# A change to a kernel

A Trainium2 kernel in raw Bass. Each change is traced through the code before it is run; then its result is given, and at the end why.

## The inputs

From the reference program:

~~~python
D_MODEL = 1024
BATCH = 1
SEQ = 512
DEPTH = 2
N_A_LAYERS = DEPTH // 2
N_B_LAYERS = DEPTH - N_A_LAYERS
S5_GROUP = 16
S5_GROUPS = D_MODEL // S5_GROUP
S5_STATE = 64
DT_MIN = 1e-3
DT_MAX = 1e-1
LAMBDA_RE_MAX = -1e-4
HEAD_DIM = 64
N_Q_HEADS = D_MODEL // HEAD_DIM
N_KV_HEADS = 4
Q_PER_KV = N_Q_HEADS // N_KV_HEADS
WINDOW = 128
BLOCK = 128
D_FF = 4 * D_MODEL
NORM_EPS = 1e-5
kernel_name = "yoco_s5_swa_sink_hybrid"
_drawn_inputs = setup_inputs
def setup_inputs(seed: int = 0) -> dict:
    key = jax.random.key(seed)
    ks = jax.random.split(key, 26)
    f32 = jnp.float32
    nrm = lambda k, shape, s: jax.random.normal(k, shape, f32) * s
    G, P, GC, D = S5_GROUPS, S5_STATE, S5_GROUP, D_MODEL
    HQ = N_Q_HEADS * HEAD_DIM
    HKV = N_KV_HEADS * HEAD_DIM
    x = jax.random.normal(ks[0], (BATCH, SEQ, D), f32)
    norm_mix = 1.0 + nrm(ks[1], (DEPTH, D), 0.02)
    norm_mlp = 1.0 + nrm(ks[2], (DEPTH, D), 0.02)
    norm_kv = 1.0 + nrm(ks[3], (D,), 0.02)
    norm_final = 1.0 + nrm(ks[4], (D,), 0.02)
    s5_a_re = -0.5 + nrm(ks[5], (N_A_LAYERS, G, P), 0.01)
    s5_a_im = (jnp.pi * jnp.arange(P, dtype=f32))[None, None, :] + nrm(ks[6], (N_A_LAYERS, G, P), 0.01)
    s5_log_dt = jax.random.uniform(ks[7], (N_A_LAYERS, G), f32, math.log(DT_MIN), math.log(DT_MAX))
    s5_b_re = nrm(ks[8], (N_A_LAYERS, G, P, GC), (2.0 * GC) ** -0.5)
    s5_b_im = nrm(ks[9], (N_A_LAYERS, G, P, GC), (2.0 * GC) ** -0.5)
    s5_c_re = nrm(ks[10], (N_A_LAYERS, G, GC, P), P ** -0.5)
    s5_c_im = nrm(ks[11], (N_A_LAYERS, G, GC, P), P ** -0.5)
    s5_d = nrm(ks[12], (N_A_LAYERS, D), 1.0)
    s5_w_glu = nrm(ks[13], (N_A_LAYERS, D, 2 * D), D ** -0.5)
    s5_b_glu = nrm(ks[14], (N_A_LAYERS, 2 * D), 0.01)
    w_kv = nrm(ks[15], (D, 2 * HKV), D ** -0.5)
    b_kv = nrm(ks[16], (2 * HKV,), 0.01)
    w_q = nrm(ks[17], (N_B_LAYERS, D, HQ), D ** -0.5)
    b_q = nrm(ks[18], (N_B_LAYERS, HQ), 0.01)
    sinks = nrm(ks[19], (N_B_LAYERS, N_Q_HEADS), 0.5)
    w_o = nrm(ks[20], (N_B_LAYERS, HQ, D), HQ ** -0.5)
    b_o = nrm(ks[21], (N_B_LAYERS, D), 0.01)
    w_mlp_in = nrm(ks[22], (DEPTH, D, D_FF), D ** -0.5)
    w_mlp_out = nrm(ks[23], (DEPTH, D_FF, D), D_FF ** -0.5)
    return {"x": x, "norm_mix": norm_mix, "norm_mlp": norm_mlp, "norm_kv": norm_kv,
            "norm_final": norm_final, "s5_a_re": s5_a_re, "s5_a_im": s5_a_im,
            "s5_log_dt": s5_log_dt, "s5_b_re": s5_b_re, "s5_b_im": s5_b_im,
            "s5_c_re": s5_c_re, "s5_c_im": s5_c_im, "s5_d": s5_d, "s5_w_glu": s5_w_glu,
            "s5_b_glu": s5_b_glu, "w_kv": w_kv, "b_kv": b_kv, "w_q": w_q, "b_q": b_q,
            "sinks": sinks, "w_o": w_o, "b_o": b_o, "w_mlp_in": w_mlp_in,
            "w_mlp_out": w_mlp_out}
def setup_inputs(seed=0):
    import zlib
    import numpy as np
    out = dict(_drawn_inputs(seed))
    spreads = {}
    factors = {'norm_mix': 6.371,
     'norm_kv': 8.0,
     'norm_final': 8.074,
     's5_a_re': 64.0,
     's5_b_glu': 8.0,
     'b_kv': 46.775,
     'b_q': 8.0,
     'sinks': 64.0,
     'b_o': 46.278}
    for name, (base, spread) in spreads.items():
        noise = np.random.default_rng([zlib.crc32(name.encode()), seed]).standard_normal(out[name].shape)
        drawn = base * np.exp(spread * noise) if base else spread * noise
        out[name] = __import__('jax').numpy.asarray(drawn.astype(out[name].dtype))
    for name, factor in factors.items():
        out[name] = (out[name] * factor).astype(out[name].dtype)
    return out
~~~

## The kernel

This version passes the check below. Parts that the changes do not touch are left out, as marked.

~~~python
from contextlib import ExitStack
import numpy as np
import concourse.bass as bass
from concourse import mybir
F32 = mybir.dt.float32
F32R = mybir.dt.float32r
ALU = mybir.AluOpType
ACT = mybir.ActivationFunctionType
AX = mybir.AxisListType
P = 128
D = 1024
L = 512
KT = D // P
FF = 4 * D
NB_FF = FF // D
EPS = 1e-5
J = 8
NK = L // J
C = 16
G = D // C
S = 64
GP = G // 2
OCT = 8
NO = G // OCT
OGP = OCT // 2
HD = 64
NQ = 16
NKV = 4
BLK = 128
NBLK = L // BLK
QUADS = 4
LAM_MAX = -1e-4
U_GLU = 0
U_MLP = (U_GLU + 2 * KT, U_GLU + 2 * KT + 2 * NB_FF * KT + 4 + 2 * KT)
U_KV = U_MLP[0] + 2 * NB_FF * KT
U_Q = U_KV + 4
U_O = U_Q + KT
NU = U_MLP[1] + 2 * NB_FF * KT
assert U_O + KT == U_MLP[1] and U_GLU == 0
PRM = {}
# ... lines 41 to 43 left out
    PRM[_name] = (_at, _at + _n)
    _at += _n
N_PRM = _at
N_LAM = PRM["log_dt"][1]
NPOW = (J + 1) + J
CST = {}
_at = 0
for _name, _n in (("pow", NPOW), ("chunk", NK), ("keep", NK), ("same_step", P), ("ident", P), ("ones", P)):
    CST[_name] = (_at, _at + _n)
    _at += _n
N_CST = _at
COL = {}
_at = 0
for _name, _n in (("b_val", KT), ("b_gate", KT), ("g_mlp0", KT), ("g_kv", KT), ("g_q", KT), ("g_mlp1", KT),
                  ("g_out", KT), ("b_k", 2), ("b_q", KT), ("b_o", KT), ("b_v", NKV * HD), ("sink", NQ)):
    COL[_name] = (_at, _at + _n)
    _at += _n
N_COL = _at
H_MLP = (KT, KT + NB_FF * KT + KT)
H_O = KT + NB_FF * KT
SETUP_EXP, SETUP_PH, SETUP_POW, SETUP_MS = 4, 10, 25, 46
STAT_A = (1, 3, 4, 5)
TWO_PI = 6.283185
PI_ = 3.1415925
ROUND = 1.5 * 2.0 ** 23
def build(nc, panels, xu_d, x_d, prm_d, ddiag_d, cst_d, mask_d, col_d, out_d):
    ctx = ExitStack()
    with ctx:
        y_dram = nc.dram_tensor("y_scratch", (G, C, J, NK), F32, kind="Internal").ap()
        def sb(name, shape, dt=F32, where=ctx):
            return where.enter_context(nc.sbuf_tensor(name, shape, dt))
        def sem(name):
            return ctx.enter_context(nc.semaphore(name))
        h = sb("h", [P, KT, L])
        raw = sb("raw", [P, 2, D])
        early = ExitStack()
        w_tmp = sb("w_tmp", [P, 4, OGP, J + 1, C], where=early)
        early.close()
        w_hi = sb("w_hi", [P, 4, D], F32R)
        w_lo = sb("w_lo", [P, 4, D], F32R)
        cst = sb("cst", [P, N_CST])
        col = sb("col", [P, N_COL])
        acc = sb("acc", [P, L])
        rstd = sb("rstd", [P, L])
        rcol = sb("rcol", [P, NBLK])
        stat = sb("stat", [P, L])
        scol = sb("scol", [P, NBLK])
        gate_sb = sb("gate_sb", [P, 2])
        t1 = sb("t1", [P, L])
        t2 = sb("t2", [P, 2, L])
        s5 = ExitStack()
        prm = sb("prm", [P, N_PRM], where=s5)
        ddiag = sb("ddiag", [C, 2, GP, C], where=s5)
        small = sb("small", [P, 16, GP], where=s5)
        ph = sb("ph", [P, GP, NPOW], where=s5)
        mag = sb("mag", [P, GP, NPOW], where=s5)
        rnd = sb("rnd", [P, GP, NPOW], where=s5)
# ... lines 101 to 112 left out
        p_ri = sb("p_ri", [P, 2, 2, OGP, J, C], where=s5)
        u_sb = sb("u_sb", [P, 2, OCT, NK], where=s5)
        w_ri = sb("w_ri", [P, 2, 2, OGP, J + 1, C], where=s5)
        v_ri = sb("v_ri", [P, 2, 2, OGP, P], where=s5)
        k_out = sb("k_out", [C, 2, OGP, P], where=s5)
        toep = sb("toep", [P, 2, 2, OGP, P], where=s5)
        decay = sb("decay", [P, 2, 2, OGP, NK], where=s5)
        rc = sb("rc", [P, 2, OGP, NK], where=s5)
        rs = sb("rs", [P, 2, OGP, NK], where=s5)
        rb = sb("rb", [P, 2, OGP, NK], where=s5)
        st = sb("st", [P, 2, 2, OGP, NK + 1], where=s5)
        y_sb = sb("y_sb", [P, 2, OCT * NK], where=s5)
        xy = sb("xy", [P, G, NK], where=s5)
        s5.close()
        hid = sb("hid", [P, 2, 2, KT, L], F32R)
# ... lines 128 to 138 left out
        s_sb = sb("s_sb", [P, 2, 4, 2 * BLK], where=over)
        mask = sb("mask", [P, NBLK, 2 * BLK], where=over)
        mx = sb("mx", [P, 2, 4], where=over)
        negm = sb("negm", [P, 2, 4], where=over)
        sm = sb("sm", [P, 2, 4], where=over)
        es = sb("es", [P, 2, 4], where=over)
        den = sb("den", [P, 2, 4], where=over)
        rden = sb("rden", [P, 2, 4], where=over)
        over.close()
        ps = ctx.enter_context(nc.psum_tensor("ps", [P, 8, 512], F32))
        s_lam, s_prm, s_cst, s_h, s_col, s_mask, s_dd = (sem(n) for n in (
            "lam_in", "prm_in", "cst_in", "h_in", "col_in", "mask_in", "ddiag_in"))
        s_xu = [sem(f"xu_in{c}") for c in range(4)]
        raw_in = [sem("raw_in0"), sem("raw_in1")]
        w_hi_done, w_split = sem("w_hi_done"), sem("w_split")
        unit_done, bank_free = sem("unit_done"), sem("bank_free")
        setup_v, setup_a = sem("setup_v"), sem("setup_a")
        frame_v, frame_a = sem("frame_v"), sem("frame_a")
        sq_ready, sq_used = sem("sq_ready"), sem("sq_used")
        zeroed, passed = sem("zeroed"), sem("passed")
        p_step, p_done = sem("p_step"), sem("p_done")
        u_step, u_done, u_copied = sem("u_step"), sem("u_done"), sem("u_copied")
        w_step, w_done = sem("w_step"), sem("w_done")
        t_mm, k_mm, b_mm, y_mm = sem("t_mm"), sem("k_mm"), sem("b_mm"), sem("y_mm")
        v_evac, k_evac, k_diag = sem("v_evac"), sem("k_evac"), sem("k_diag")
        b_read, rot, st_done = sem("b_read"), sem("rot"), sem("st_done")
        t_in = [sem("toep_in0"), sem("toep_in1")]
        gelu_done = sem("gelu_done")
        y_out = [sem("y_out0"), sem("y_out1")]
        y_back = [sem("y_back0"), sem("y_back1")]
        y_hi, y_lo = sem("y_hi"), sem("y_lo")
        sig_done, glu_val = sem("sig_done"), sem("glu_val")
        h_added, sq_tmp, sq_acc = sem("h_added"), sem("sq_tmp"), sem("sq_acc")
        n_hi, n_lo = sem("n_hi"), sem("n_lo")
        stat_mm, stat_v, stat_a = sem("stat_mm"), sem("stat_v"), sem("stat_a")
        stat_col_mm, stat_c = sem("stat_col_mm"), sem("stat_c")
        hid_t, hid_sq, hid_hi, hid_lo = sem("hid_t"), sem("hid_sq"), sem("hid_hi"), sem("hid_lo")
        kv_tmp, kv_done, pads = sem("kv_tmp"), sem("kv_done"), sem("pads")
        q_tmp, q_done = sem("q_tmp"), sem("q_done")
        q_staged, s_mm, s_masked, m_step = sem("q_staged"), sem("s_mm"), sem("s_masked"), sem("m_step")
        p_exp, es_done, den_done, rden_done = sem("p_exp"), sem("es_done"), sem("den_done"), sem("rden_done")
        pt_mm, pt_v, pt_a = sem("pt_mm"), sem("pt_v"), sem("pt_a")
        o_mm, o_norm, ot_mm, ot_hi, ot_lo = sem("o_mm"), sem("o_norm"), sem("ot_mm"), sem("ot_hi"), sem("ot_lo")
        out_t, out_s = sem("out_tile"), sem("out_stored")
        def wait(eng, s, value):
            if not (isinstance(value, int) and value <= 0):
                eng.wait_ge(s, value)
        def C_(name):
            a, b = CST[name]
            return cst[:, a:b]
        def COLS(name):
            a, b = COL[name]
            return col[:, a:b]
        def PR(name):
            a, b = PRM[name]
            return prm[:, a:b]
        def octets(eng, stages, frame=None, frame_end=None, late=None):
            if frame:
                frame(0)
            if frame_end:
                frame_end(0)
            for o in range(-1, 2):
                for stage, lag in stages:
                    if 0 <= o - lag:
                        stage(o - lag, (o - lag) % 2)
                if frame and o == -1:
                    frame(1)
                if frame_end and o == -1:
                    frame_end(1)
            with eng.Fori(1, NO // 2 - 1) as i:
                if frame:
                    frame(i + 1)
                for s in range(2):
                    for stage, lag in stages:
                        stage(2 * i + (s - lag), (s - lag) % 2)
                if frame_end:
                    frame_end(i + 1)
            for o in range(NO - 2, NO + 1):
                if o == NO and late:
                    late()
                for stage, lag in stages:
                    if o - lag < NO:
                        stage(o - lag, (o - lag) % 2)
        def swapped_first(ahead, here):
            def ahead_(o, q):
                if not (isinstance(o, int) and o == 1):
                    ahead(o, q)
            def here_(o, q):
                here(o, q)
                if isinstance(o, int) and o == 0:
                    ahead(1, 1)
            return [(ahead_, -1), (here_, 0)]
        ident, ones = C_("ident"), C_("ones")
        block = ctx.enter_context(nc.Block())
        @block.sync
        def _(sp):
            sp.dma_start(prm[:, 0:N_LAM], prm_d[:, 0:N_LAM]).then_inc(s_lam, 16)
            sp.dma_start(cst[:], cst_d).then_inc(s_cst, 16)
            for c in range(4):
                part = slice(2 * c * OCT, (2 * c + 2) * OCT)
                sp.dma_start(xy[:, part, :], xu_d[:, part, :]).then_inc(s_xu[c], 16)
            sp.dma_start(prm[:, N_LAM:], prm_d[:, N_LAM:]).then_inc(s_prm, 16)
            sp.dma_start(ddiag[:], ddiag_d).then_inc(s_dd, 16)
            sp.dma_start(col[:], col_d).then_inc(s_col, 16)
            for s in range(2):
                sp.dma_start(raw[:, s, :], panels[s]).then_inc(raw_in[s], 16)
            sp.dma_start(h[:], x_d).then_inc(s_h, 16)
            def toeplitz(o, q):
                wait(sp, k_diag, o + 1)
                wait(sp, zeroed, 3)
                for j in range(J):
                    sp.dma_start(toep[j * C:(j + 1) * C, q, :, :, j * C:].rearrange("p e g n -> p (e g) n"),
                                 k_out[:, :, :, 0:(J - j) * C].rearrange("p e g n -> p (e g) n")
                                 ).then_inc(t_in[q], 16)
            def turn(o, q):
                wait(sp, gelu_done, o + 1)
                for j in range(J):
                    sp.dma_start(y_dram[bass.ds(o * OCT, OCT), :, j, :].rearrange("g c k -> c g k"),
                                 y_sb[j * C:(j + 1) * C, q, :].rearrange("c (g k) -> c g k", g=OCT)
                                 ).then_inc(y_out[q], 16)
                wait(sp, y_out[q], 16 * J * (o // 2 + 1))
                sp.dma_start(xy[:, bass.ds(o * OCT, OCT), :].rearrange("p g k -> p (g k)"),
                             y_dram[bass.ds(o * OCT, OCT)].rearrange("g c j k -> (g c) (j k)")
                             ).then_inc(y_back[q], 16)
            def next_panels():
                for u in (2, 3):
                    wait(sp, w_split, u - 1)
                    sp.dma_start(raw[:, u % 2, :], panels[u]).then_inc(raw_in[u % 2], 16)
            octets(sp, [(toeplitz, 0), (turn, 1)], late=next_panels)
            wait(sp, y_lo, KT)
            sp.dma_start(mask[:], mask_d).then_inc(s_mask, 16)
            with sp.Fori(2, NU // 2) as i:
                for s in range(2):
                    sp.wait_ge(w_split, 2 * i + s - 1)
                    sp.sem_inc(passed, 1)
                    sp.wait_ge(unit_done, 2 * i + s - 3)
                    sp.sem_inc(passed, 1)
                    sp.dma_start(raw[:, s, :], panels[2 * i + s]).then_inc(raw_in[s], 16)
            for m in range(KT):
                wait(sp, out_t, m + 1)
                sp.dma_start(out_d[m], h[:, m, :]).then_inc(out_s, 16)
            sp.wait_ge(out_s, 16 * KT)
        @block.gpsimd
        def _(pool):
            def gate():
                nc.gpsimd.tensor_tensor(gate_sb[:, 0:1], gate_sb[:, 1:2], gate_sb[:, 1:2], ALU.mult)
            nc.gpsimd.memset(gate_sb[:], 0.0).then_inc(zeroed, 1)
            wait(pool, zeroed, 1)
            nc.gpsimd.memset(st[:], 0.0).then_inc(zeroed, 1)
            nc.gpsimd.memset(toep[:], 0.0).then_inc(zeroed, 1)
            def readout(o, q):
                c_re = prm[:, bass.ds(PRM["c_re"][0] + o * OGP * C, OGP * C)].rearrange(
                    "p (g c) -> p g c", c=C).unsqueeze(2).to_broadcast([P, OGP, J + 1, C])
                c_im = prm[:, bass.ds(PRM["c_im"][0] + o * OGP * C, OGP * C)].rearrange(
                    "p (g c) -> p g c", c=C).unsqueeze(2).to_broadcast([P, OGP, J + 1, C])
                def lam(table):
                    return table[:, bass.ds(o * OGP, OGP), 0:J + 1].unsqueeze(3).to_broadcast([P, OGP, J + 1, C])
# ... lines 296 to 299 left out
                pool.wait_ge(w_step, 4 * o + 4)
                wait(pool, y_mm, o - 1)
                gate()
                nc.gpsimd.tensor_tensor(w_ri[:, q], w_tmp[:, 0:3:2], w_tmp[:, 1:4:2], ALU.add).then_inc(w_done, 1)
                r8 = mag[:, bass.ds(o * OGP, OGP), J:J + 1].to_broadcast([P, OGP, NK])
                for ri in range(2):
                    ins = nc.gpsimd.tensor_tensor(decay[:, q, ri], r8,
                                                  C_("keep").unsqueeze(1).to_broadcast([P, OGP, NK]), ALU.mult)
                ins.then_inc(w_done, 1)
# ... lines 309 to 312 left out
            readout(0, 0)
            wait(pool, sq_ready, NO)
            for o in range(NO):
                part = xy[:, o * OCT:(o + 1) * OCT, :]
                nc.gpsimd.tensor_tensor(part, part, PR("g_in")[:, o * OCT:(o + 1) * OCT].unsqueeze(2).to_broadcast(
                    [P, OCT, NK]), ALU.mult).then_inc(u_step, 1)
            readout(1, 1)
            with pool.Fori(1, NO // 2) as i:
                readout(2 * i, 0)
                readout(2 * i + 1, 1)
            wait(pool, w_done, 2 * NO)
            with pool.Fori(0, NU // 4) as i:
                for s in range(4):
# ... lines 326 to 329 left out
                    pool.wait_ge(w_hi_done, 4 * i + s + 1)
                    nc.gpsimd.tensor_tensor(w_lo[:, s, :], raw[:, s % 2, :], w_hi[:, s, :].bitcast(F32),
                                            ALU.subtract).then_inc(w_split, 1)
        @block.scalar
        def _(a):
            act_fn = nc.scalar.activation
            wait(a, s_lam, 16)
            act_fn(small[:, 0], PR("log_dt"), ACT.Exp).then_inc(setup_a, 1)
            wait(a, setup_v, SETUP_EXP)
            act_fn(small[:, 4], small[:, 3], ACT.Tanh, scale=0.5).then_inc(setup_a, 1)
            act_fn(mag[:], mag[:], ACT.Exp).then_inc(setup_a, 1)
            wait(a, setup_v, SETUP_PH)
            act_fn(l_im[:], ph[:], ACT.Sin, scale=TWO_PI).then_inc(setup_a, 1)
            act_fn(l_re[:], ph[:], ACT.Sin, scale=PI_).then_inc(setup_a, 1)
            for o in range(NO):
                wait(a, s_xu[o // 2], 16)
                wait(a, sq_used, o - 1)
                act_fn(y_sb[:, o % 2, :], xy[:, o * OCT:(o + 1) * OCT, :].rearrange("p g k -> p (g k)"),
                       ACT.Square).then_inc(sq_ready, 1)
            wait(a, setup_v, SETUP_MS)
            act_fn(rstd_u[:, 0], rstd_u[:, 1], ACT.Sqrt).then_inc(setup_a, 1)
            def frame(c):
                wait(a, frame_v, 5 * c + 3)
                pairs = bass.ds(8 * c, 8)
                act_fn(sink_[:, pairs], phk[:], ACT.Sin, scale=TWO_PI).then_inc(frame_a, 1)
                act_fn(cosk[:, pairs], phk[:], ACT.Sin, scale=PI_).then_inc(frame_a, 1)
            def copy_u(o, q):
                wait(a, u_done, o + 1)
                wait(a, b_mm, o - 1)
                act_fn(u_sb[:, q].rearrange("p g k -> p (g k)"),
                       xy[:, bass.ds(o * OCT, OCT), :].rearrange("p g k -> p (g k)"), ACT.Copy).then_inc(u_copied, 1)
            def evacuate_v(o, q):
                wait(a, t_mm, o + 1)
                act_fn(v_ri[:, q].rearrange("p r g n -> p r (g n)"), ps[:, 0:2, :], ACT.Copy).then_inc(v_evac, 1)
            def evacuate_k(o, q):
                wait(a, k_mm, o + 1)
                wait(a, t_in[1 - q], 16 * J * ((o + 1) // 2))
                act_fn(k_out[:].rearrange("p e g n -> p e (g n)"), ps[0:C, 2:4, :], ACT.Copy).then_inc(k_evac, 1)
            def gelu(o, q):
                wait(a, y_mm, o + 1)
                wait(a, y_out[1 - q], 16 * J * ((o + 1) // 2))
                act_fn(y_sb[:, q, :].rearrange("p (g e k) -> p e g k", e=2, k=NK),
                       ps[:, 5:7, 0:OGP * NK].rearrange("p e (g k) -> p e g k", k=NK),
                       ACT.Gelu_apprx_tanh).then_inc(gelu_done, 1)
            octets(a, [(copy_u, -1), *swapped_first(evacuate_v, evacuate_k), (gelu, 1)], frame)
            for o in range(NO):
                wait(a, y_back[o % 2], 16 * (o // 2 + 1))
                act_fn(hid[:, 0, 0, o, :], xy[:, o * OCT:(o + 1) * OCT, :].rearrange("p g k -> p (g k)"),
                       ACT.Copy).then_inc(y_hi, 1)
            def norm_hi(added, m, outs):
                wait(a, h_added, added)
                for g, dst in outs:
                    act_fn(dst[:, 0, bass.ds(m, 1), :].rearrange("p a n -> p (a n)"),
                           h[:, bass.ds(m, 1), :].rearrange("p a n -> p (a n)"),
                           ACT.Copy, scale=col[:, bass.ds(COL[g][0] + m, 1)]).then_inc(n_hi, 1)
            def root(n):
                wait(a, stat_v, 2 * n + 2)
                act_fn(rstd[:], stat[:], ACT.Sqrt).then_inc(stat_a, 1)
            wait(a, s_h, 16)
            wait(a, s_col, 16)
            with a.Fori(0, KT // 2) as i:
                for e in range(2):
                    a.wait_ge(unit_done, 4 * i + 2 * e + 2)
                    act_fn(t2[:, e, :], ps[:, 2 * e + 1, :], ACT.Sigmoid,
                           bias=col[:, bass.ds(COL["b_gate"][0] + 2 * i + e, 1)]).then_inc(sig_done, 1)
                    norm_hi(2 * i + e + 1, 2 * i + e, [("g_mlp0", act)])
            def mlp(layer):
                n0 = H_MLP[layer]
                root(0 if layer == 0 else 2)
                def hidden(b, par):
                    for m in range(KT):
                        n = NB_FF * KT * layer + KT * b + m
                        a.wait_ge(hid_sq, n + 1)
                        act_fn(hid[:, par, 0, m, :], t2[:, m % 2, :], ACT.Copy).then_inc(hid_hi, 1)
                with a.Fori(0, NB_FF // 2) as i:
                    hidden(2 * i, 0)
# ... lines 406 to 411 left out
            wait(a, stat_c, 2)
            act_fn(rcol[:], scol[:], ACT.Sqrt).then_inc(stat_a, 1)
            def stage(n, u):
                q = u % 2
                Q = QUADS * n + u
                wait(a, q_done, KT)
                wait(a, pads, 1)
                wait(a, s_mm, Q - 1)
                for e in range(2):
                    r = slice(64 * e, 64 * e + 64)
                    act_fn(qstage[r, q, e:e + 3:2, :], qT[r, 2 * u:2 * u + 2, bass.ds(n * BLK, BLK)],
                           ACT.Copy, scale=HD ** -0.5).then_inc(q_staged, 1)
            def exps(n, u):
                q = u % 2
                Q = QUADS * n + u
                a.wait_ge(m_step, 4 * Q + 4)
                act_fn(es[:, q, :], sm[:, q, :], ACT.Exp).then_inc(es_done, 1)
                for i in range(4):
                    act_fn(s_sb[:, q, i, :], s_sb[:, q, i, :], ACT.Exp, bias=negm[:, q, i:i + 1],
                           accum_out=den[:, q, i:i + 1]).then_inc(p_exp, 1)
            def turned(n, u):
                q = u % 2
                Q = QUADS * n + u
                a.wait_ge(pt_mm, Q + 1)
                act_fn(pT[:, q, 0:2].rearrange("p i b n -> p (i b n)"), ps[:, 4, :], ACT.Copy).then_inc(pt_a, 1)
            def o_hi(n, u):
                q = u % 2
                Q = QUADS * n + u
                a.wait_ge(ot_mm, Q + 1)
                act_fn(hid[:, 0, 0, 2 * u:2 * u + 2, bass.ds(n * BLK, BLK)],
                       ps[:, 7, q * 256:q * 256 + 256].rearrange("p (t n) -> p t n", t=2),
                       ACT.Copy).then_inc(ot_hi, 1)
            skewed(a, [(turned, 2), (stage, -1), (o_hi, 3), (exps, 0)], lambda: stage(0, 0))
            with a.Fori(0, KT) as m:
# ... lines 446 to 449 left out
        def _(v):
            tt, ts, stt = nc.vector.tensor_tensor, nc.vector.tensor_scalar, nc.vector.scalar_tensor_tensor
            count = [0]
            def link(ins):
                count[0] += 1
                ins.then_inc(setup_v, 1)
                v.wait_ge(setup_v, count[0])
            def sm_(i):
                return small[:, i]
            def turns(dst, tmp):
                link(ts(tmp, dst, ROUND, ROUND, ALU.add, ALU.subtract))
                link(tt(dst, dst, tmp, ALU.subtract))
# ... lines 462 to 517 left out
            link(tt(x_im[:], x_im[:], tmp, ALU.add))
            wait(v, sq_used, NO)
            link(nc.vector.tensor_reduce(rstd_u[:, 0], ps[:, 7, :].rearrange("p (g k) -> p k g", k=NK), AX.X, ALU.add))
            link(ts(rstd_u[:, 0], rstd_u[:, 0], 1.0 / D, EPS, ALU.mult, ALU.add))
# ... lines 522 to 525 left out
            wait(v, s_prm, 16)
            def frame(c):
                pairs = bass.ds(8 * c, 8)
                wait(v, frame_a, 2 * c)
                tt(phk[:], small[:, 6, pairs].unsqueeze(2).to_broadcast([P, 8, NK]),
                   C_("chunk").unsqueeze(1).to_broadcast([P, 8, NK]), ALU.mult).then_inc(frame_v, 1)
                v.wait_ge(frame_v, 5 * c + 1)
                ts(phr[:], phk[:], ROUND, ROUND, ALU.add, ALU.subtract).then_inc(frame_v, 1)
                v.wait_ge(frame_v, 5 * c + 2)
                tt(phk[:], phk[:], phr[:], ALU.subtract).then_inc(frame_v, 1)
            def frame_end(c):
                pairs = bass.ds(8 * c, 8)
                v.wait_ge(frame_a, 2 * c + 2)
                tt(cosk[:, pairs], cosk[:, pairs], cosk[:, pairs], ALU.mult).then_inc(frame_v, 1)
                v.wait_ge(frame_v, 5 * c + 4)
                ts(cosk[:, pairs], cosk[:, pairs], -2.0, 1.0, ALU.mult, ALU.add).then_inc(frame_v, 1)
            def project(o, q):
                def b(name):
                    return prm[:, bass.ds(PRM[name][0] + o * OGP * C, OGP * C)].rearrange(
                        "p (g c) -> p g c", c=C).unsqueeze(2).to_broadcast([P, OGP, J, C])
                def x(table):
                    return table[:, bass.ds(o * OGP, OGP), :].unsqueeze(3).to_broadcast([P, OGP, J, C])
# ... lines 548 to 558 left out
            def inputs(o, q):
                wait(v, u_step, o + 1)
                part = xy[:, bass.ds(o * OCT, OCT), :]
                tt(part, part, rstd_u[:, 0].unsqueeze(1).to_broadcast([P, OCT, NK]), ALU.mult).then_inc(u_done, 1)
            def run_states(o, q):
                cos = cosk[:, bass.ds(o * OGP, OGP), :].rearrange("p g k -> p (g k)").unsqueeze(1).to_broadcast([P, 2, OGP * NK])
                sin = sink_[:, bass.ds(o * OGP, OGP), :].rearrange("p g k -> p (g k)").unsqueeze(1).to_broadcast([P, 2, OGP * NK])
                def flat(t):
                    return t.rearrange("p r g k -> p r (g k)")
# ... lines 568 to 570 left out
                wait(v, st_done, 2 * o)
                wait(v, b_mm, o + 1)
                tt(flat(rc[:]), b, cos, ALU.mult).then_inc(rot, 1)
                tt(flat(rs[:]), b, sin, ALU.mult).then_inc(b_read, 1)
# ... lines 575 to 588 left out
                wait(v, zeroed, 3)
                wait(v, y_mm, o - 1)
                tt(st[:, q, 0, :, 1:], rc[:, 0], rs[:, 1], ALU.subtract).then_inc(st_done, 1)
                tt(st[:, q, 1, :, 1:], rs[:, 0], rc[:, 1], ALU.add).then_inc(st_done, 1)
                wait(v, k_evac, o + 1)
                tt(k_out[:, :, :, 0:C], k_out[:, :, :, 0:C],
                   ddiag[:, :, bass.ds(o * OGP, OGP), :], ALU.add).then_inc(k_diag, 1)
            octets(v, [(inputs, -1), (project, -1), (run_states, 0)], frame, frame_end)
            for o in range(NO):
                wait(v, y_hi, o + 1)
                tt(hid[:, 0, 1, o, :], xy[:, o * OCT:(o + 1) * OCT, :].rearrange("p g k -> p (g k)"),
                   hid[:, 0, 0, o, :].bitcast(F32), ALU.subtract).then_inc(y_lo, 1)
            def tile(t, m):
                return t[:, bass.ds(m, 1), :].rearrange("p a n -> p (a n)")
            def normed(added, norm, n_base, m, outs):
                v.wait_ge(h_added, added)
                tt(t1[:], tile(h, m), tile(h, m), ALU.mult).then_inc(sq_tmp, 1)
                v.wait_ge(sq_tmp, norm * KT + m + 1)
                v.wait_ge(sq_acc, norm * (KT + 1) + m + 1)
                tt(acc[:], acc[:], t1[:], ALU.add).then_inc(sq_acc, 1)
                for i, (g, dst) in enumerate(outs):
                    v.wait_ge(n_hi, n_base + i + 1)
                    stt(tile(dst[:, 1], m), tile(h, m), col[:, bass.ds(COL[g][0] + m, 1)],
                        tile(dst[:, 0], m).bitcast(F32), ALU.mult, ALU.subtract).then_inc(n_lo, 1)
            def inverse(n, cols=False):
                wait(v, stat_mm, n + 1)
                if cols:
# ... lines 616 to 638 left out
            def mlp(layer):
# ... lines 640 to 642 left out
                def hidden(b, par):
                    for m in range(KT):
                        U = base + m + (0 if isinstance(b, int) and b == 0 else 2 * KT * b - KT)
                        n = NB_FF * KT * layer + KT * b + m
                        v.wait_ge(unit_done, U + 1)
                        stt(t1[:], ps[:, m % 4, :], 0.0, rstd[:], ALU.max, ALU.mult).then_inc(bank_free, 1)
                        v.wait_ge(bank_free, 4 + U + 1)
                        tt(t2[:, m % 2, :], t1[:], t1[:], ALU.mult).then_inc(hid_sq, 1)
                        v.wait_ge(hid_hi, n + 1)
                        tt(hid[:, par, 1, m, :], t2[:, m % 2, :], hid[:, par, 0, m, :].bitcast(F32),
                           ALU.subtract).then_inc(hid_lo, 1)
                def output(b, last):
                    U0 = base + 2 * KT * b + (KT if last else 2 * KT)
                    a0 = n0 + KT * b
                    with v.Fori(0, KT // 4) as i:
                        for s in range(4):
# ... lines 659 to 662 left out
                            v.wait_ge(bank_free, 4 + U0 + 1 + m)
                            v.sem_inc(h_added, 1)
                            if last and layer == 0:
                                normed(a0 + m + 1, 1, KT + 2 * m, m, [("g_kv", act), ("g_q", hid[:, 0])])
# ... lines 667 to 669 left out
                with v.Fori(0, NB_FF // 2 - 1) as i:
                    hidden(2 * i + 1, 1)
                    output(2 * i, False)
                    hidden(2 * i + 2, 0)
                    output(2 * i + 1, False)
                hidden(NB_FF - 1, 1)
                output(NB_FF - 2, False)
                output(NB_FF - 1, True)
            mlp(0)
            inverse(1, cols=True)
            wait(v, stat_a, STAT_A[1])
            nc.vector.memset(kT[:, :, 0:BLK], 0.0).then_inc(pads, 1)
# ... lines 682 to 688 left out
            for t in range(2):
# ... lines 690 to 694 left out
                v.wait_ge(kv_done, 2 + 4 * (t + 1))
                v.sem_inc(bank_free, 1)
            wait(v, kv_done, 10)
            nc.vector.memset(qstage[:], 0.0).then_inc(pads, 1)
# ... lines 699 to 707 left out
            def maxima(n, u):
                q = u % 2
                Q = QUADS * n + u
# ... lines 711 to 721 left out
            def denominators(n, u):
                q = u % 2
                Q = QUADS * n + u
                v.wait_ge(p_exp, 4 * Q + 4)
                tt(den[:, q], den[:, q], es[:, q], ALU.add).then_inc(den_done, 1)
                v.wait_ge(den_done, Q + 1)
                nc.vector.reciprocal(rden[:, q], den[:, q]).then_inc(rden_done, 1)
            def turned(n, u):
                q = u % 2
                Q = QUADS * n + u
                v.wait_ge(pt_mm, Q + 1)
                ts(pT[:, q, 2:4].rearrange("p i b n -> p (i b n)"), ps[:, 5, :], 1.0, None, ALU.mult).then_inc(pt_v, 1)
            def normalize(n, u):
                q = u % 2
                Q = QUADS * n + u
                v.wait_ge(o_mm, Q + 1)
                v.wait_ge(rden_done, Q + 1)
                tt(o_sb[:, q], ps[:, 6, q * 256:q * 256 + 256].rearrange("p (i d) -> p i d", d=HD),
                   rden[:, q].unsqueeze(2).to_broadcast([P, 4, HD]), ALU.mult).then_inc(o_norm, 1)
            def o_low(n, u):
                q = u % 2
                Q = QUADS * n + u
                v.wait_ge(ot_hi, Q + 1)
                tt(hid[:, 0, 1, 2 * u:2 * u + 2, bass.ds(n * BLK, BLK)],
                   ps[:, 7, q * 256:q * 256 + 256].rearrange("p (t n) -> p t n", t=2),
                   hid[:, 0, 0, 2 * u:2 * u + 2, bass.ds(n * BLK, BLK)].bitcast(F32),
                   ALU.subtract).then_inc(ot_lo, 1)
            skewed(v, [(turned, 2), (maxima, 0), (normalize, 2), (denominators, 1), (o_low, 3)])
            with v.Fori(0, KT // 4) as i:
                for s in range(4):
# ... lines 752 to 755 left out
                    v.wait_ge(bank_free, 4 + U_O + 1 + m)
                    v.sem_inc(h_added, 1)
                    normed(H_O + m + 1, 2, 3 * KT + m, m, [("g_mlp1", act)])
            mlp(1)
# ... lines 760 to 764 left out
        def _(pe):
            mm, turn = nc.tensor.matmul, nc.tensor.transpose
            wait(pe, s_cst, 16)
            for o in range(NO):
                wait(pe, sq_ready, o + 1)
                mm(ps[:, 7, :], C_("same_step"), y_sb[:, o % 2, :], start=(o == 0), stop=(o == NO - 1)
                   ).then_inc(sq_used, 1)
            def fold(o, q):
                wait(pe, p_done, o + 1)
                wait(pe, v_evac, o)
                for ri in range(2):
                    for g in range(OGP):
                        last = turn(ps[:, ri, g * P:(g + 1) * P], p_ri[:, q, ri, g].rearrange("p j c -> p (j c)"), ident)
                last.then_inc(t_mm, 1)
            def sums(o, q):
                wait(pe, v_evac, o + 1)
                wait(pe, u_copied, o + 1)
                wait(pe, b_read, o)
                for g in range(OGP):
                    for e in range(2):
                        for ri in range(2):
                            last = mm(ps[64 * e:64 * e + 64, 4, (ri * OGP + g) * NK:(ri * OGP + g + 1) * NK],
                                      v_ri[:, q, ri, g, 64 * e:64 * e + 64], u_sb[:, q, 2 * g + e, :],
                                      start=True, stop=True)
                last.then_inc(b_mm, 1)
            def lags(o, q):
                wait(pe, w_done, 2 * o + 1)
                wait(pe, k_evac, o)
                pe.sem_inc(passed, 1)
                for g in range(OGP):
                    for e in range(2):
                        r = slice(64 * e, 64 * e + 64)
                        for ri in range(2):
                            last = mm(ps[0:C, 2 + e, g * P:(g + 1) * P], p_ri[r, q, ri, g, J - 1, :],
                                      w_ri[r, q, ri, g, 0:J, :].rearrange("p j c -> p (j c)"),
                                      start=(ri == 0), stop=(ri == 1))
                last.then_inc(k_mm, 1)
            def outputs(o, q):
                wait(pe, t_in[q], 16 * J * (o // 2 + 1))
                wait(pe, st_done, 2 * o + 2)
                wait(pe, gelu_done, o)
                for g in range(OGP):
                    for e in range(2):
                        r = slice(64 * e, 64 * e + 64)
                        out = ps[:, 5 + e, g * NK:(g + 1) * NK]
                        mm(out, toep[:, q, e, g, :], xy[:, bass.ds(o * OCT + 2 * g + e, 1), :].rearrange("p g k -> p (g k)"), start=True, stop=False)
                        for ri in range(2):
                            last = mm(out, w_ri[r, q, ri, g, 1:J + 1, :].rearrange("p j c -> p (j c)"),
                                      st[r, q, ri, g, 0:NK], start=False, stop=(ri == 1))
                last.then_inc(y_mm, 1)
            octets(pe, [(sums, 0), *swapped_first(fold, lags), (outputs, 1)])
            def unit(U, s, x, ready=None):
                pe.wait_ge(w_split, U + 1)
                pe.wait_ge(bank_free, U + 1)
                for k in range(KT):
                    if ready is not None:
                        wait(pe, ready[0], ready[1] + ready[2] * k)
                    w = slice(k * P, (k + 1) * P)
                    mm(ps[:, s, :], w_hi[:, s, w], x[:, 0, k, :], start=(k == 0), stop=False)
                    mm(ps[:, s, :], w_hi[:, s, w], x[:, 1, k, :], start=False, stop=False)
                    last = mm(ps[:, s, :], w_lo[:, s, w], x[:, 0, k, :], start=False, stop=(k == KT - 1))
                last.then_inc(unit_done, 1)
            def units(n, U0, x, ready=None):
                with pe.Fori(0, n // 4) as i:
                    for s in range(4):
                        unit(U0 + 4 * i + s, s, x, ready)
            def stats(norm):
                wait(pe, sq_acc, (norm + 1) * (KT + 1))
                mm(ps[:, 7, :], ones, acc[:], start=True, stop=True).then_inc(stat_mm, 1)
            def mlp(layer):
                base = U_MLP[layer]
                n_lo0 = 0 if layer == 0 else 3 * KT
                for s in range(4):
                    unit(base + s, s, act, (n_lo, n_lo0 + 1, 1))
                    if s == 0:
                        stats(2 * layer)
                units(4, base + 4, act)
                def second(b, U0, par):
                    pe.wait_ge(hid_lo, NB_FF * KT * layer + KT * b + KT)
                    units(KT, U0, hid[:, par])
# ... lines 845 to 852 left out
            for pair in ((0, 1), (2, 3)):
                pe.wait_ge(w_split, pair[1] + 1)
                pe.wait_ge(bank_free, 4)
                for k in range(KT):
                    wait(pe, y_lo, k + 1)
                    w = slice(k * P, (k + 1) * P)
                    for s in pair:
                        mm(ps[:, s, :], w_hi[:, s, w], hid[:, 0, 0, k, :], start=(k == 0), stop=False)
                        mm(ps[:, s, :], w_hi[:, s, w], hid[:, 0, 1, k, :], start=False, stop=False)
                        last = mm(ps[:, s, :], w_lo[:, s, w], hid[:, 0, 0, k, :], start=False, stop=(k == KT - 1))
                        if k == KT - 1:
                            last.then_inc(unit_done, 1)
            units(2 * KT - 4, U_GLU + 4, hid[:, 0])
            mlp(0)
            for t in range(2):
                unit(U_KV + t, t, act, (n_lo, KT + 1, 2))
                if t == 0:
                    stats(1)
                    for n in range(NBLK):
                        last = mm(ps[:, 6, n:n + 1], acc[:, n * P:(n + 1) * P], ones[:, 0:1], start=True, stop=True)
                    last.then_inc(stat_col_mm, 1)
            for t in range(2):
# ... lines 875 to 877 left out
                for n in range(NBLK):
                    tok = slice(n * P, (n + 1) * P)
                    for k in range(KT):
                        w = slice(k * P, (k + 1) * P)
                        mm(ps[:, s, tok], act[:, 0, k, tok], w_hi[:, s, w], start=(k == 0), stop=False)
                        mm(ps[:, s, tok], act[:, 0, k, tok], w_lo[:, s, w], start=False, stop=False)
                        last = mm(ps[:, s, tok], act[:, 1, k, tok], w_hi[:, s, w], start=False, stop=(k == KT - 1))
                last.then_inc(unit_done, 1)
            units(KT, U_Q, hid[:, 0], (n_lo, KT + 2, 2))
            def scores(n, u):
                q = u % 2
                Q = QUADS * n + u
# ... lines 890 to 895 left out
                for i in range(4):
                    last = mm(ps[:, 2 * q + i // 2, (i % 2) * 2 * BLK:(i % 2 + 1) * 2 * BLK], qstage[:, q, i, :],
                              kT[:, u // 2, bass.ds(n * BLK, 2 * BLK)], start=True, stop=True)
                last.then_inc(s_mm, 1)
            def turn_p(n, u):
                q = u % 2
                Q = QUADS * n + u
                pe.wait_ge(p_exp, 4 * Q + 4)
                wait(pe, pt_a, Q)
                wait(pe, pt_v, Q)
                for i in range(4):
                    for b in range(2):
                        at = (i % 2) * 2 * BLK + b * BLK
                        last = turn(ps[:, 4 + i // 2, at:at + BLK], s_sb[:, q, i, b * BLK:(b + 1) * BLK], ident)
                last.then_inc(pt_mm, 1)
            def mix(n, u):
                q = u % 2
                Q = QUADS * n + u
# ... lines 914 to 916 left out
                for i in range(4):
                    kvh = 2 * (u // 2) + i % 2
                    for b in range(2):
                        last = mm(ps[:, 6, q * 256 + i * HD:q * 256 + (i + 1) * HD], pT[:, q, i, b, :],
                                  v_sb[:, bass.ds(n + b, 1), kvh * HD:(kvh + 1) * HD].rearrange("p a d -> p (a d)"),
                                  start=(b == 0), stop=(b == 1))
                last.then_inc(o_mm, 1)
            def turn_o(n, u):
                q = u % 2
                Q = QUADS * n + u
                pe.wait_ge(o_norm, Q + 1)
                wait(pe, ot_lo, Q)
                for t in range(2):
                    last = turn(ps[:, 7, q * 256 + t * P:q * 256 + (t + 1) * P],
                                o_sb[:, q, 2 * t:2 * t + 2, :].rearrange("p e d -> p (e d)"), ident)
                last.then_inc(ot_mm, 1)
            skewed(pe, [(scores, 0), (mix, 2), (turn_o, 3), (turn_p, 1)])
# ... lines 934 to 937 left out
def skewed(eng, stages, before=None):
    last = QUADS * NBLK
# ... lines 940 to 954 left out
def _feature_rows(a):
    return a.T.reshape(KT, P, L).transpose(1, 0, 2)
def _panels(w):
    n = w.shape[1] // P
    return w.reshape(KT, P, n, P).transpose(2, 1, 0, 3).reshape(n, P, KT * P)
def kernel(**inputs):
# ... lines 961 to 964 left out
    def states(a):
        a = a.reshape((GP, 2, S) + a.shape[2:])
        return np.moveaxis(a, 0, 2).reshape((P, GP) + a.shape[3:])
    def cols(a):
        return a.reshape(-1, P).T
    def rows(a):
        return np.broadcast_to(a, (P, a.size))
# ... lines 972 to 977 left out
    def mlp(layer):
        w_in = _panels(f["w_mlp_in"][layer])
        w_out = [_panels(f["w_mlp_out"][layer][b * D:(b + 1) * D]) for b in range(NB_FF)]
        order = [w_in[0:KT]]
        for b in range(1, NB_FF):
            order += [w_in[b * KT:(b + 1) * KT], w_out[b - 1]]
        order.append(w_out[NB_FF - 1])
        return [p for block in order for p in block]
# ... lines 986 to 1022 left out
    arrays = {k + "_in": np.ascontiguousarray(v) for k, v in arrays.items()}
    nc = bacc.Bacc("TRN2", target_bir_lowering=False, num_devices=1)
    aps = [nc.dram_tensor(k, v.shape, F32, kind="ExternalInput").ap() for k, v in arrays.items()]
    out = nc.dram_tensor("out", (KT, P, L), F32, kind="ExternalOutput").ap()
# ... lines 1027 to 1030 left out
~~~

## The check

Each version is built for the chip and then run in the instruction-level simulator with its race detector on. The run must end, and the outputs must be finite and agree with the reference within bounds. A version can fail by a data race, a semaphore race, a deadlock, NaN or inf, wrong values, a read of memory that it has not written, or a refusal by the build. The simulator fills memory that was never written with NaN and refuses most reads of bytes that still belong to an earlier tile. The race detector takes semaphore waits and drains, with what follows from them, as order. Queue order serves between TensorE's matmuls and transposes, except in the row-tile case below; on another engine it does not order a compute instruction's write after an earlier compute instruction's read, whatever the distance. It also counts as data races, when nothing orders them, two engines on one PSUM bank and 32-partition quadrant, reads included; two matmuls from different row tiles of one tiling mode into one bank and quadrant; and two Pool instructions in which different Q7 cores both read or both write the same 16 partitions, the cores being counted from each operand's start partition. A wait on an engine's compute instruction covers its earlier compute instructions. Most reads of SBUF or PSUM bytes last written under another tensor's name are refused, padding included.

## Change 1, to the kernel above

~~~diff
--- before.py
+++ after.py
@@ -69,7 +69,6 @@
 def build(nc, panels, xu_d, x_d, prm_d, ddiag_d, cst_d, mask_d, col_d, out_d):
     ctx = ExitStack()
     with ctx:
-        y_dram = nc.dram_tensor("y_scratch", (G, C, J, NK), F32, kind="Internal").ap()
         def sb(name, shape, dt=F32, where=ctx):
             return where.enter_context(nc.sbuf_tensor(name, shape, dt))
         def sem(name):
@@ -164,8 +163,7 @@
         b_read, rot, st_done = sem("b_read"), sem("rot"), sem("st_done")
         t_in = [sem("toep_in0"), sem("toep_in1")]
         gelu_done = sem("gelu_done")
-        y_out = [sem("y_out0"), sem("y_out1")]
-        y_back = [sem("y_back0"), sem("y_back1")]
+        y_evac, y_turned = sem("y_evac"), sem("y_turned")
         y_hi, y_lo = sem("y_hi"), sem("y_lo")
         sig_done, glu_val = sem("sig_done"), sem("glu_val")
         h_added, sq_tmp, sq_acc = sem("h_added"), sem("sq_tmp"), sem("sq_acc")
@@ -213,7 +211,7 @@
                         stage(2 * i + (s - lag), (s - lag) % 2)
                 if frame_end:
                     frame_end(i + 1)
-            for o in range(NO - 2, NO + 1):
+            for o in range(NO - 2, NO + 2):
                 if o == NO and late:
                     late()
                 for stage, lag in stages:
@@ -250,21 +248,11 @@
                     sp.dma_start(toep[j * C:(j + 1) * C, q, :, :, j * C:].rearrange("p e g n -> p (e g) n"),
                                  k_out[:, :, :, 0:(J - j) * C].rearrange("p e g n -> p (e g) n")
                                  ).then_inc(t_in[q], 16)
-            def turn(o, q):
-                wait(sp, gelu_done, o + 1)
-                for j in range(J):
-                    sp.dma_start(y_dram[bass.ds(o * OCT, OCT), :, j, :].rearrange("g c k -> c g k"),
-                                 y_sb[j * C:(j + 1) * C, q, :].rearrange("c (g k) -> c g k", g=OCT)
-                                 ).then_inc(y_out[q], 16)
-                wait(sp, y_out[q], 16 * J * (o // 2 + 1))
-                sp.dma_start(xy[:, bass.ds(o * OCT, OCT), :].rearrange("p g k -> p (g k)"),
-                             y_dram[bass.ds(o * OCT, OCT)].rearrange("g c j k -> (g c) (j k)")
-                             ).then_inc(y_back[q], 16)
             def next_panels():
                 for u in (2, 3):
                     wait(sp, w_split, u - 1)
                     sp.dma_start(raw[:, u % 2, :], panels[u]).then_inc(raw_in[u % 2], 16)
-            octets(sp, [(toeplitz, 0), (turn, 1)], late=next_panels)
+            octets(sp, [(toeplitz, 0)], late=next_panels)
             wait(sp, y_lo, KT)
             sp.dma_start(mask[:], mask_d).then_inc(s_mask, 16)
             with sp.Fori(2, NU // 2) as i:
@@ -355,7 +343,7 @@
                 act_fn(cosk[:, pairs], phk[:], ACT.Sin, scale=PI_).then_inc(frame_a, 1)
             def copy_u(o, q):
                 wait(a, u_done, o + 1)
-                wait(a, b_mm, o - 1)
+                wait(a, y_mm, o - 1)
                 act_fn(u_sb[:, q].rearrange("p g k -> p (g k)"),
                        xy[:, bass.ds(o * OCT, OCT), :].rearrange("p g k -> p (g k)"), ACT.Copy).then_inc(u_copied, 1)
             def evacuate_v(o, q):
@@ -365,15 +353,20 @@
                 wait(a, k_mm, o + 1)
                 wait(a, t_in[1 - q], 16 * J * ((o + 1) // 2))
                 act_fn(k_out[:].rearrange("p e g n -> p e (g n)"), ps[0:C, 2:4, :], ACT.Copy).then_inc(k_evac, 1)
+            y_rows = y_sb[0:NK].rearrange("p a n -> p (a n)")
+            def evacuate_y(o, q):
+                wait(a, y_mm, o + 1)
+                wait(a, y_turned, o)
+                act_fn(y_rows.rearrange("p (j g c) -> p g j c", j=J, g=OCT),
+                       ps[0:NK, 5:7, :].rearrange("p a (g j c) -> p (a g) j c", j=J, c=C), ACT.Copy).then_inc(y_evac, 1)
             def gelu(o, q):
-                wait(a, y_mm, o + 1)
-                wait(a, y_out[1 - q], 16 * J * ((o + 1) // 2))
-                act_fn(y_sb[:, q, :].rearrange("p (g e k) -> p e g k", e=2, k=NK),
-                       ps[:, 5:7, 0:OGP * NK].rearrange("p e (g k) -> p e g k", k=NK),
+                wait(a, y_turned, o + 1)
+                act_fn(xy[:, bass.ds(o * OCT, OCT), :].rearrange("p g k -> p (g k)"), ps[:, 7, :],
                        ACT.Gelu_apprx_tanh).then_inc(gelu_done, 1)
-            octets(a, [(copy_u, -1), *swapped_first(evacuate_v, evacuate_k), (gelu, 1)], frame)
+            ahead, here = swapped_first(evacuate_v, evacuate_k)
+            octets(a, [(copy_u, 0), (evacuate_y, 2), ahead, here, (gelu, 2)], frame)
             for o in range(NO):
-                wait(a, y_back[o % 2], 16 * (o // 2 + 1))
+                wait(a, gelu_done, o + 1)
                 act_fn(hid[:, 0, 0, o, :], xy[:, o * OCT:(o + 1) * OCT, :].rearrange("p g k -> p (g k)"),
                        ACT.Copy).then_inc(y_hi, 1)
             def norm_hi(added, m, outs):
@@ -802,17 +795,28 @@
             def outputs(o, q):
                 wait(pe, t_in[q], 16 * J * (o // 2 + 1))
                 wait(pe, st_done, 2 * o + 2)
-                wait(pe, gelu_done, o)
+                wait(pe, y_evac, o)
                 for g in range(OGP):
                     for e in range(2):
                         r = slice(64 * e, 64 * e + 64)
-                        out = ps[:, 5 + e, g * NK:(g + 1) * NK]
-                        mm(out, toep[:, q, e, g, :], xy[:, bass.ds(o * OCT + 2 * g + e, 1), :].rearrange("p g k -> p (g k)"), start=True, stop=False)
+                        gg = 2 * g + e
+                        out = ps[0:NK, 5 + gg // 4, (gg % 4) * P:(gg % 4 + 1) * P]
+                        mm(out, u_sb[:, q, gg, :], toep[:, q, e, g, :], start=True, stop=False)
                         for ri in range(2):
-                            last = mm(out, w_ri[r, q, ri, g, 1:J + 1, :].rearrange("p j c -> p (j c)"),
-                                      st[r, q, ri, g, 0:NK], start=False, stop=(ri == 1))
+                            last = mm(out, st[r, q, ri, g, 0:NK],
+                                      w_ri[r, q, ri, g, 1:J + 1, :].rearrange("p j c -> p (j c)"),
+                                      start=False, stop=(ri == 1))
                 last.then_inc(y_mm, 1)
-            octets(pe, [(sums, 0), *swapped_first(fold, lags), (outputs, 1)])
+            def turn_y(o, q):
+                wait(pe, y_evac, o + 1)
+                wait(pe, gelu_done, o)
+                pe.sem_inc(passed, 1)
+                for j in range(J):
+                    last = turn(ps[:, 7, j * NK:(j + 1) * NK],
+                                y_sb[0:NK].rearrange("p a n -> p (a n)")[:, j * P:(j + 1) * P], ident[0:NK, 0:NK])
+                last.then_inc(y_turned, 1)
+            ahead, here = swapped_first(fold, lags)
+            octets(pe, [ahead, (sums, 0), here, (turn_y, 2), (outputs, 1)])
             def unit(U, s, x, ready=None):
                 pe.wait_ge(w_split, U + 1)
                 pe.wait_ge(bank_free, U + 1)
~~~

### Trace

1. The diff in order.
   - `y_dram` is removed. `y_out[2]` and `y_back[2]` give way to `y_evac` and `y_turned`.
   - The `octets` epilogue runs to o = NO+1.
   - SP loses `turn`.
   - ACT: `copy_u` moves to lag 0 and waits `y_mm`. `evacuate_y` copies banks 5 and 6 to `y_sb[0:64]`. `gelu` copies bank 7 to `xy`. The `hid` copy waits `gelu_done`.
   - PE: `outputs` swaps operands, with out `[64,128]` in bank `5 + gg // 4`. `turn_y` transposes into bank 7. The stage order becomes fold, sums, lags, turn_y, outputs.

2. Trip counts, with NO = 8. A stage of lag 2 never runs in the prologue (o = -1..1). The Fori has i = 1, 2, so o = 2..5 gives stages 0..3. The epilogue o = 6..9 gives 4..7. Lag 1 gives 0 at o=1, 1..4 in the loop, then 5, 6, 7; at o=9 `o - lag < NO` rejects 8. Lag -1 ends with 7 at o=6. `late` still runs once, at o=8, after every `toeplitz`. Each stage runs exactly eight times.

3. Shapes of `outputs`. `u_sb[:, q, gg, :]` is [128,64] and `toep[:, q, e, g, :]` is [128,128], so out is [k, (j c)] = [64,128]. This is the transpose of the former product. `st[r,...,0:NK]` is [64,64] against `w_ri` [64,128], again the transpose. Eight groups of 128 fp32 fill 512 columns in each of banks 5 and 6, so no matmul crosses a bank. Each group closes before the next `start=True`. The Trainium skill's PSUM page says such a start clears bits but not data, so finished neighbours keep their values.

4. Layout. `evacuate_y` reads (a g), j, c with strides 128, 16, 1; the a stride of 512 equals 4·128, so the merge is regular. It writes (j g c), 1024 floats, the full free size of `y_sb`. `turn_y` takes columns j·128..j·128+127, indexed (g c), over 64 partitions and uses a 64×64 identity. The result is [128, 64] at bank 7 columns j·64. Partition (g c), free (j k), matches the removed DMA's "(g c) (j k)". GELU is elementwise, so applying it after the transpose gives the same values.

5. Is `u_sb` overwritten too early? Its readers are `sums(o-2)` and now `outputs(o-2)`. `copy_u(o)` has `wait(a, y_mm, o - 1)`, met only after `outputs(o-2)`; `sums(o-2)` lies earlier on PE and is covered. For o=2 the value is 1, after `outputs(0)`.

6. `y_sb`: `evacuate_y(o)` waits `y_turned >= o`, so the readers in `turn_y(o-1)` are done. The first one waits `y_mm >= 1`, which covers the setup matmuls that read `y_sb`. Bank 7: `turn_y(o)` waits `gelu_done >= o`. The setup reduce of bank 7 by VectorE precedes `inputs`, hence `u_done`, `u_copied` and then PE. Banks 5 and 6: `outputs(o)` waits `y_evac >= o`, so evacuation o-1 is over.

7. `gelu(o)` writes the xy octet that `copy_u(o)` read on the same ACT queue. The chain `u_copied`, `sums(o)`, `y_turned`, `wait(a, y_turned, o + 1)` orders it by semaphores. The matmul in `outputs` no longer reads `xy`. The later `hid` copy waits `gelu_done >= o+1`, and VectorE's read follows `y_hi`.

8. Does moving fold ahead of sums break `v_ri`? `fold(o+1)` waits `v_evac >= o+1`, so banks 0 and 1 are free. `evacuate_v(o+1)` overwrites the slot of o-1; its `t_mm` wait covers `sums(o-1)`, issued an iteration before. It closes.

9. Deadlock, middle trip o. ACT: copy_u(o) and evacuate_y(o-2) need outputs(o-2), and evacuate_y(o-2) needs turn_y(o-3); all lie in PE trip o-1. evacuate_v(o+1) needs fold(o+1), first in PE trip o. evacuate_k(o) needs lags(o), whose predecessor sums(o) needs copy_u(o), already issued, and `b_read >= o`. gelu(o-2) needs turn_y(o-2), which needs evacuate_y(o-2), already past, and gelu(o-3) of trip o-1. outputs(o-1) needs run_states(o-1) and its toeplitz DMA. On VectorE, project(o+1) comes after run_states(o-1), whose printed waits are `b_mm >= o`, `y_mm >= o-2` and `k_evac >= o`, all from trip o-1. Parts of project, run_states and readout are left out.
   - First trips: fold(0), then sums(0) with copy_u(0), lags(0), fold(1); here evacuate_v(1) follows evacuate_k(0) on ACT. No circle.
   - Last: o=8 has turn_y(6), outputs(7); o=9 has evacuate_y(7), turn_y(7), gelu(7).

10. `hid` overlays the S5 buffers. ACT reaches its first `hid` write after `y_turned >= 8`, so PE is finished with all of them. The mask DMA still waits `y_lo >= KT`. `toep[q]` is refilled only after `k_diag`, itself after `y_mm >= o-1`.

11. Row tiles. The state matmuls use rows 0:64 for e=0 and 64:128 for e=1. Formerly the banks were `5 + e`; now e=0 and e=1 of one g share bank `5 + gg // 4`, partitions 0:64. Is this two row tiles of one mode in one bank and quadrant? The issue order is: e=0 toep (K=128), two matmuls on rows 0:64, e=1 toep (K=128), two on rows 64:128, then the next g's toep. Each change of row tile has a full-row matmul into that same bank between. The check names row tiles of one tiling mode; a K=128 matmul is another mode and uses both halves of the rows. Queue order serves from the tile to the full matmul and from the full matmul to the next tile, so order follows through it. The Trainium skill's TensorE page also has matmuls starting and completing in program order. The Trainium skill does not spell out a chain through a full-row matmul, so this remains the weakest closure; a purely pairwise test would report B.

12. `passed` gains increments on PE, but no printed line waits on it. `turn_y` uses only row tile 0, so bank 7 sees no mixed tiles.

13. Every buffer exchange closes by a semaphore, and the algebra is preserved. The riskiest access is the e=1 state matmul in the bank that e=0 just wrote, closed by `mm(out, u_sb[:, q, gg, :], toep[:, q, e, g, :], start=True, stop=False)` standing between them. The forecast is a pass, with a data race as the main alternative.

Verdict before the run: it passes the check (chance of passing: 57 in 100).

### Result

The version failed with a data race.

~~~text
PsumBankConflict: PSUM bank conflict (core 0): PE WRITE(ps) and the earlier PE WRITE(ps) both use PSUM bank 5, partitions 0-31, and nothing orders them: the earlier instruction is PE instruction #99 and engine PE is only synchronized with PE instructions through #56. PSUM collision: two Tensor Engine matmuls from different row tiles (stationary operands at SBUF partitions 0 and 64, tiling mode 64x64) write the same PSUM bank quadrant (partitions 0-63 and 0-63) without ordering. The PE array runs different row tiles of one tiling mode concurrently; on trn2 this is NRT error 1004 (PSUM_COLLISION) at 4 or more fp32 columns per matmul and silently wrong sums at 1-2 columns.
Prior Instruction I-3932 :  PE Matmult out=[dt.float32@ps_set+2560:[[4096, 64], [1, 128]]] in=[dt.float32@w_ri_set+592:[[2304, 64], [1, 128]], dt.float32@st_set+260:[[1040, 64], [1, 64]]] start_tensor_calc=False stop_tensor_calc=True tile_size=(64, 64) tile_position=(0, 0) 
Current Instruction I-3934 :  PE Matmult out=[dt.float32@ps_set+2688:[[4096, 64], [1, 128]]] in=[dt.float32@w_ri_set+147472:[[2304, 64], [1, 128]], dt.float32@st_set+66560:[[1040, 64], [1, 64]]] start_tensor_calc=False stop_tensor_calc=False tile_size=(64, 64) tile_position=(64, 0) 
~~~

## Trying a fix

Step 11 raised this access but closed it wrongly. In `outputs(0)`, g=0, both `5 + gg // 4` values are 5. The prior write at `ps_set+2560` is the e=0 state matmul, tile position (0, 0); the current one at +2688 is e=1's, position (64, 0). Both use tiling mode 64x64, bank 5 and partitions 0-63. The K=128 toep matmul standing between supplies no order: PE is synchronized with itself only through #56, while the prior write is #99. The line `out = ps[0:NK, 5 + gg // 4, ...]` set this off. Each row tile needs its own bank, as the former `5 + e` gave; the evacuation must then interleave g and e. A semaphore between the row tiles would also do, but needs a wait at every change within a bank. `lags` already uses bank `2 + e`.

~~~diff
--- before.py
+++ after.py
@@ -358,6 +358,8 @@
                 wait(a, y_mm, o + 1)
                 wait(a, y_turned, o)
-                act_fn(y_rows.rearrange("p (j g c) -> p g j c", j=J, g=OCT),
-                       ps[0:NK, 5:7, :].rearrange("p a (g j c) -> p (a g) j c", j=J, c=C), ACT.Copy).then_inc(y_evac, 1)
+                for e in range(2):
+                    ins = act_fn(y_rows.rearrange("p (j g e c) -> p e g j c", j=J, e=2, c=C)[:, e],
+                                 ps[0:NK, 5 + e, :].rearrange("p (g j c) -> p g j c", j=J, c=C), ACT.Copy)
+                ins.then_inc(y_evac, 1)
             def gelu(o, q):
                 wait(a, y_turned, o + 1)
@@ -801,5 +803,5 @@
                         r = slice(64 * e, 64 * e + 64)
                         gg = 2 * g + e
-                        out = ps[0:NK, 5 + gg // 4, (gg % 4) * P:(gg % 4 + 1) * P]
+                        out = ps[0:NK, 5 + e, g * P:(g + 1) * P]
                         mm(out, u_sb[:, q, gg, :], toep[:, q, e, g, :], start=True, stop=False)
                         for ri in range(2):
~~~

Bank 5 now receives only rows 0:64 and bank 6 only rows 64:128, besides full-row matmuls. Four groups of 128 columns fill each bank exactly. The two copies write disjoint columns j·128 + g·32 + e·16 + c, the order that `turn_y` reads, and the second alone raises `y_evac`, so counts stay. Each copy has three free dimensions. The main risk is a later fault that the early stop hid, in `turn_y`, `gelu` or left-out waits. Chance of passing: 82 in 100.

The patched version passed the check.

The pass confirms that separate banks for the two row tiles, with the evacuation reordered to match, remove the pair from the program; the patched version was not run on a chip. The patch cures the fault, adds no wait and keeps the transposed products and the path without DRAM. It gives up the single evacuation copy for two. The two hunks were tested together only.

## Why change 1 failed

The rule comes from the check: queue order serves between TensorE instructions except across row tiles of one tiling mode in one bank and quadrant, and a full-row matmul between two such row tiles is no exception to that. Before the change, `5 + e` gave each row tile its own bank. The PSUM page measures this collision on silicon; whether the intervening full-row matmul would separate the pair on a chip was not run.

The trace in hindsight. Step 11 found the exact pair and dismissed it: "Queue order serves from the tile to the full matmul and from the full matmul to the next tile, so order follows through it." That chain was assumed. The check's text excludes row tiles of one tiling mode in one bank and quadrant from queue order, and the PSUM page leaves synchronization between row tiles to software. The step also leaned on matmuls completing in program order, although the PSUM page reports collisions between row tiles despite that.

The printed code showed the danger: the old `out = ps[:, 5 + e, g * NK:(g + 1) * NK]` kept e=0 and e=1 apart although a full-row `toep` matmul stood between them there too. `lags` also keeps its row tiles apart, by bank `2 + e`.

Step 9 says that the waits of `run_states(o-1)` are all from trip o-1; `y_mm >= o-2` is met by `outputs(o-3)`, one trip earlier, and the printed waits of `run_states` on `st_done` and `zeroed`, also met earlier, are missing from its list; neither slip does harm. Step 13 says that every buffer exchange closes by a semaphore, yet names a matmul as what closes the riskiest access; its forecast falls with step 11. For the patched version step 6 holds, and so does the column order of `y_sb` in step 4; the single merged read over `(a g)` described there is replaced by the two copies.

To carry over. When a change remaps matmul outputs to PSUM banks, check that matmuls from different row tiles of one tiling mode, here with operands at partitions 0 and 64, still write different banks or quadrants or are ordered by a semaphore wait or an explicit drain; a full-row matmul issued between them does not count as order for the checker.
